# A change to a kernel

A Trainium2 kernel in raw Bass. Each change is traced through the code before it is run; then its result is given, and at the end why.

## The inputs

From the reference program:

~~~python
D_MODEL = 2048
BATCH = 1
SEQ = 256
DEPTH = 1
ATTN_WIDTH = D_MODEL // 2
ATTN_HEAD_DIM = 128
N_ATTN_HEADS = ATTN_WIDTH // ATTN_HEAD_DIM
SSM_WIDTH = D_MODEL - ATTN_WIDTH
SSM_HEAD_DIM = 64
N_SSM_HEADS = SSM_WIDTH // SSM_HEAD_DIM
N_SSM_GROUPS = 2
SSM_HEADS_PER_GROUP = N_SSM_HEADS // N_SSM_GROUPS
D_STATE = 128
SSM_CONV = 4
SSM_CHUNK = 256
SSM_CONV_CH = SSM_WIDTH + 2 * N_SSM_GROUPS * D_STATE
MOBA_BLOCK = 256
MOBA_TOPK = 3
MOBA_Q_CHUNK = 32
REL_BUCKETS = 32
REL_MAX_DIST = 128
FFN_DIM = 5632
FFN_CONV = 3
IN_COLS = 3 * ATTN_WIDTH + 2 * SSM_WIDTH + 2 * N_SSM_GROUPS * D_STATE + N_SSM_HEADS
EPS = 1e-6
GRID_W = 64
MEM_LEN = 256
NA_HEADS = 8
NA_HEAD_DIM = 128
NA_WIDTH = NA_HEADS * NA_HEAD_DIM
NA_ROWS_MAX = 8
NA_COLS = 16
MLA_HEADS = 8
MLA_Q_RANK = 512
MLA_KV_RANK = 256
MLA_NOPE_DIM = 128
MLA_ROPE_DIM = 64
MLA_V_DIM = 128
MLA_QK_DIM = MLA_NOPE_DIM + MLA_ROPE_DIM
MLA_WIDTH = MLA_HEADS * MLA_V_DIM
ROPE_THETA = 10000.0
Q_BLOCK = 128
X_HEADS = 4
def setup_inputs(seed=0):
    out = dict(first_inputs(seed))
    for name, value in second_inputs(seed + 1).items():
        if name != "x":
            out[name + "_2"] = value
    return out
def setup_inputs(seed=0):
    import zlib
    import numpy as np
    out = dict(_drawn_inputs(seed))
    spreads = {}
    factors = {'norm_mix_g': 2.761,
     'conv_ssm_b': 8.0,
     'd_skip': 4.111,
     'ssm_norm_g': 3.47,
     'norm_ffn_g': 3.278,
     'conv_ffn_b': 8.0,
     'ln_mix_2': 2.926,
     'q_norm_2': 8.0,
     'kv_norm_2': 4.916,
     'na_out_norm_2': 5.122,
     'mla_out_norm_2': 5.479,
     'ln_mem_2': 8.0,
     'mem_norm_2': 8.0,
     'ln_ffn_2': 5.037,
     'final_norm_2': 2.789}
    for name, (base, spread) in spreads.items():
        noise = np.random.default_rng([zlib.crc32(name.encode()), seed]).standard_normal(out[name].shape)
        drawn = base * np.exp(spread * noise) if base else spread * noise
        out[name] = __import__('jax').numpy.asarray(drawn.astype(out[name].dtype))
    for name, factor in factors.items():
        out[name] = (out[name] * factor).astype(out[name].dtype)
    return out
~~~

## The kernel

This version passes the check below. Parts that the changes do not touch are left out, as marked.

~~~python
from contextlib import ExitStack
import numpy as np
import concourse.bass as bass
from concourse import mybir
F32 = mybir.dt.float32
F32R = mybir.dt.float32r
I32 = mybir.dt.int32
ALU = mybir.AluOpType
ACT = mybir.ActivationFunctionType
AX_X = mybir.AxisListType.X
P = 128
D = 2048
S = 256
# ... lines 14 to 16 left out
MASKED = -3.0e38
TILE = 2048
HALF = TILE // 2
RAW = 4
# ... lines 21 to 27 left out
GRID = 64
# ... lines 29 to 36 left out
H0 = {k: 2 * v for k, v in T0.items()}
GROUPS = [("msum", 1), ("xk", 4), ("xv", 4), ("xs", 2), ("dt", 1), ("bz", 3), ("qkv", 6), ("wb", 4), ("wa", 4), ("up", 22), ("down", 2),
          ("wc", 2), ("wq", 1), ("krot", 1), ("wk", 5), ("uq", 3), ("rot", 1), ("ukv", 4), ("wa2", 4),
          ("wb2", 4), ("xq", 4), ("xo", 4), ("gu", 22), ("down2", 2)]
G0, _g = {}, 0
for _name, _n in GROUPS:
    G0[_name] = _g
# ... lines 44 to 50 stand in the diff
for _end, _places in ADA_RINGS:
    for _k in range(_end - _n):
        _i = _k % len(_places)
        _count[_i] += 1
        ADA_AT.append(_places[_i])
        ADA_TURN.append(_count[_i])
        ADA_LAST.append(_user[_i])
# ... lines 58 to 64 stand in the diff
       ("lnmem_g", 16), ("mem_g", 16), ("lnffn_g", 16), ("fin2_g", 16), ("dtb", 16), ("alog", 16)]
V0, _v = {}, 0
# ... lines 67 to 76 left out
NCONST = _c
# ... lines 78 to 84 left out
def al_before(name):
    return AL0[name]
# ... lines 87 to 91 left out
NORM = {_n: _i + 1 for _i, _n in enumerate(["mem", "mix", "mixs", "moba", "ffn", "lnmix", "qkv", "na", "mla",
                                            "lnmem", "lnffn", "fin2"])}
def win2_group(g):
    return G0["wc"] + g if g < 2 else G0["wq"] if g == 2 else G0["wk"] + g - 3
# ... lines 96 to 110 stand in the diff
            return n0 + (n1 - n0) * (h - a) // (b - a)
def block_program(nc, stream, ada, xT, memT, vecs, consts, onehot, relb, rpb_dram, out, rel_small,
                  rel_dram, k_dram, v_dram):
    ctx = ExitStack()
    with ctx:
        def sb(name, shape, dt=F32):
            return ctx.enter_context(nc.sbuf_tensor(name, shape, dt))
        def sem(name):
            return ctx.enter_context(nc.semaphore(name))
        raw = sb("raw", [P, RAW, TILE])
# ... lines 121 to 125 left out
        arena = sb("arena", [P, 15 * 1024])
        work = sb("work", [P, 4096])
        rstd = sb("rstd", [P, 3 * S])
        vec = sb("vec", [P, NVEC])
        con = sb("con", [P, NCONST])
# ... lines 131 to 135 left out
        def region(r, chunks=8, at=0):
# ... lines 137 to 150 left out
        bias = work[:, 0:1024].rearrange("p (r n) -> p r n", r=2)
# ... lines 152 to 160 left out
        def xtok(t, lo, n):
            half, at = lo // 512, lo % 512
            return stage_v[:, lo:lo + n] if t == 0 else v_r[:, half, 512 + at:512 + at + n]
        scratch = arena[:, 14336:15360]
# ... lines 165 to 172 left out
        def over_chunks(row, n):
            return row.unsqueeze(1).broadcast_to([P, n, S])
# ... lines 175 to 182 left out
        def ffn_pair(p):
            return work[:, 2048 + p % 4 * 512:2560 + p % 4 * 512].rearrange("p (c t) -> p c t", t=S)
        def early(k):
            return arena[:, 10240 + k * S:10240 + (k + 1) * S]
        def ada_part(p):
# ... lines 188 to 194 stand in the diff
        ada_landed = [sem(f"ada_landed{i}") for i in range(4)]
        hi_ready, lo_ready = sem("hi_ready"), sem("lo_ready")
        half_used = sem("half_used")
        evac = [sem("evac0"), sem("evac1")]
# ... lines 199 to 203 left out
        tmp_ready, ah_ready, al_ready = sem("tmp_ready"), sem("ah_ready"), sem("al_ready")
# ... lines 205 to 208 left out
        bias_landed = [sem("bias_landed0"), sem("bias_landed1")]
# ... lines 210 to 217 left out
        xt_ready, xt_copied, gram_ready, gram_masked = (sem("xt_ready"), sem("xt_copied"),
                                                        sem("gram_ready"), sem("gram_masked"))
# ... lines 220 to 226 stand in the diff
        tok_ps, tok_ready = sem("tok_ps"), sem("tok_ready")
# ... lines 228 to 234 left out
        def const(name, a=0, b=None):
            width = dict(CONST)[name]
            return con[:, C0[name] + a:C0[name] + (width if b is None else b)]
        def acc(G):
            return ps[:, 2 * (G % 2):2 * (G % 2) + 2, :].rearrange("p b (c t) -> p (b c) t", t=S)
        def acc_two(g):
            return ps[:, 4 * (g % 2):4 * (g % 2) + 4, :].rearrange("p c (a t) -> p c a t", t=S)
        def low_sums(g):
            return work[:, 2048 + g % 2 * 1024:3072 + g % 2 * 1024].rearrange("p (c t) -> p c t", t=S)
        def acc_tok(G):
            return ps[:, 2 * (G % 2):2 * (G % 2) + 2, :]
# ... lines 246 to 252 stand in the diff
            return acc(u)[:, 0:chunks, :]
# ... lines 254 to 259 left out
        def _(sp):
            def stream_tile(t, first=False, i=None, step=4):
                if not first:
                    sp.wait_ge(lo_ready, 2 * t - 2 * RAW + 2 if i is None else i * 2 * step + (2 * t - 2 * RAW + 2))
                sp.dma_start(raw[:, t % RAW], stream[t if i is None else i * step + t])\
                  .then_inc(raw_landed[t % RAW], 16)
            def ada_row(n):
                if ADA_LAST[n] is not None:
# ... lines 268 to 303 stand in the diff
            for n in range(issued, 160):
                ada_row(n)
            for t in range(93, 101):
                stream_tile(t)
            with sp.Fori(0, 8) as g:
                for s in range(8):
                    stream_tile(101 + s, i=g, step=8)
                    if s % 2 == 0:
                        n = g * 4 + (160 + s // 2)
                        sp.wait_ge(ada_used, n - 1)
                        sp.dma_start(ada_slot(160 + s // 2 % 2), ada[n]).then_inc(ada_landed[s // 2 % 2], 16)
# ... lines 315 to 329 left out
            for q in range(4):
                sp.wait_ge(out_ready, q + 1)
                sp.dma_start(out[:, 4 * q:4 * q + 4, :], res[:, 4 * q:4 * q + 4, :]).then_inc(s_out, 16)
            sp.wait_ge(s_out, 64)
        @block.gpsimd
        def _(pool):
            pool.memset(ones[:, :], 1.0).then_inc(ones_ready, 1)
            def low_part(h, i=None):
                pool.wait_ge(hi_ready, h + 1 if i is None else i * 8 + (h + 1))
# ... lines 339 to 346 left out
        def _(act):
            def hi(h, base):
# ... lines 349 to 355 stand in the diff
                         raw[:, tile_slot, (base % 2) * HALF:(base % 2 + 1) * HALF]).then_inc(hi_ready, 1)
            def his(base, n, h=None):
                for i in range(n):
                    hi(h, base + i)
            def group_done(halves):
                act.wait_ge(half_used, halves)
# ... lines 362 to 371 left out
            def operand(name, q, at, free):
# ... lines 373 to 375 left out
                act.copy(a_hi[:, at:at + 4, :], tmp_of(k)).then_inc(ah_ready, 1)
            def load_bias(u, kind, h):
                slot = bias[:, u % 2, :]
                if kind == "moba":
                    for qt in range(2):
                        src = bass.AP(rel_dram.tensor, h * P * REL + S - 1 - P * qt, [[REL - 1, P], [1, S]])
                        act.dma_start(slot[:, qt * S:(qt + 1) * S], src).then_inc(bias_landed[u % 2], 16)
                else:
                    for qt in range(2):
                        for a in range(2):
# ... lines 386 to 389 left out
                            act.dma_start(dst.rearrange("p (r c) -> p r c", c=GRID), src)\
                               .then_inc(bias_landed[u % 2], 16)
# ... lines 392 to 407 left out
            def head_operand(u, queries, at, gain, free):
                act.wait_ge(o_ready, u + 1)
                o = ps[:, 6 + u % 2, 0:S]
                act.activation(queries, o, ACT.Square).then_inc(hsq_ready, 1)
# ... lines 412 to 434 stand in the diff
                act.dma_start(dst, stage(g)).then_inc(spill[g % 2], 16)
            def half_out(hs):
                if hs >= 2:
                    act.wait_ge(ada_summed, hs // 2)
                act.wait_ge(ada_used, 16 * hs + 16)
                p = hs % 2
                act.copy(ada_acc[:, p * 1024:(p + 1) * 1024], ada_part(p)).then_inc(acc_out, 1)
# ... lines 442 to 451 left out
            for h in range(2, 64):
# ... lines 453 to 456 left out
                    square2(3, memory[:, 12:16, :])
# ... lines 458 to 475 stand in the diff
                    act.wait_ge(spill[g % 2], 16 * (2 + g // 2))
# ... lines 477 to 548 left out
            def beside(a, b):
                for h in range(a, b):
                    hi(None, h + 3)
                    if h + 1 == H0["wb"]:
                        mixs_high(1)
                    if h + 2 == H0["wb"]:
                        mixs_high(0)
                    if h < H0["wb"] and (h + 1 - hq) % 8 == 0:
                        qkv_out((h - hq) // 8)
# ... lines 558 to 879 left out
        def _(pe):
# ... lines 881 to 961 left out
            def ada_sum(s, bank=7, at=0):
                pe.wait_ge(acc_out, min(2 * s + 2, ADA_PSUM))
                if 2 * s + 2 > ADA_PSUM:
                    pe.wait_ge(ada_used, 32 * (s + 1))
                if s:
                    pe.wait_ge(mod_ready, s)
                for c in range(16):
                    mm = pe.matmul(ps[:, bank, at + c:at + c + 1], ada_acc[:, c * P:(c + 1) * P], ones[:, 0:1],
                                   start=True, stop=True, skip_group_check=True)
                mm.then_inc(ada_summed, 1)
# ... lines 972 to 978 left out
            def transposed(src, o):
                for t in range(2):
                    mm = pe.transpose(o[:, t * P:(t + 1) * P], src[:, t * P:(t + 1) * P], ident)
# ... lines 982 to 988 stand in the diff
            early4 = [early(k) for k in range(4)]
            for n in range(64):
                if n == 7:
# ... lines 992 to 1004 stand in the diff
                else:
                    half_of("N", "xv", n - 32)
            groups("T", "xs", 0, 2, al=al_before("mix"))
# ... lines 1008 to 1027 left out
            def beside(a, b):
                for h in range(a, b):
                    n = h - H0["qkv"]
                    if n < 48:
                        half_of("T" if n < 32 else "N", "qkv", n)
                    else:
                        half_of("T", "wb", n - 48, 4, 8, al_before("mixs") if n < 52 else None)
# ... lines 1035 to 1048 left out
            for g in range(2):
                pe.matmul(ps[:, 4 + g, 0:S], bc_r[:, g, 0:P], bc_r[:, 2 + g, :], start=True, stop=True,
                          skip_group_check=True)
                pe.matmul(ps[:, 4 + g, S:S + P], bc_r[:, g, P:S], bc_r[:, 2 + g, P:S], start=True,
                          stop=True, skip_group_check=True).then_inc(gram_ready, 1)
# ... lines 1054 to 1082 left out
            for h in range(STATE_HEADS):
                if h + 1 < STATE_HEADS:
                    segment(h + 1)
                beside(ssm_until(h), ssm_until(h + 1))
                if h == 12:
                    pe.wait_ge(mod_ready, 4)
                state_out(h)
                if h == 11:
                    pe.wait_ge(y_done, 5)
                    ada_sum(3, 4, S)
            beside(ssm_until(STATE_HEADS), hq + 36)
            row_sums("mixs", (ps[:, 6, 0:S], [early(0)]), (ps[:, 6, S:2 * S], [early(1)]))
            beside(hq + 36, hq + 38)
            def scores(u):
# ... lines 1097 to 1099 left out
                if u == 16:
                    for G in (G0["uq"] + 1, G0["uq"] + 2, G0["ukv"], G0["ukv"] + 1):
                        pe.wait_ge(evac[G % 2], G // 2 + 1)
                    pe.wait_ge(rot_done, 2)
# ... lines 1104 to 1114 left out
            def bank_free(u):
                if u >= 2:
                    pe.wait_ge(al_ready, moba_at(u - 2) + 1 if u < 10 else al_before("na") + u - 9)
# ... lines 1118 to 1145 left out
            for u in range(8):
                if u < 7:
                    scores(u + 1)
                beside(moba_until(2 * u - 1), moba_until(2 * u))
                turn(u)
                beside(moba_until(2 * u), moba_until(2 * u + 1))
# ... lines 1152 to 1166 stand in the diff
            for k in range(3):
                pe.matmul(ps[:, 4, 0:S], ones[:, :], early(k), start=k == 0, stop=False, skip_group_check=True)
            for p in range(2):
# ... lines 1170 to 1173 left out
                for j in range(2 * p, 2 * p + 2):
# ... lines 1175 to 1180 stand in the diff
                half_two(H0["up"] + n, 0, 2 * n, n == 0, n == 7)
# ... lines 1182 to 1185 left out
            def down(name, hs0, within=None):
                G, base = G0[name], H0[name]
                outs = [[acc(G), acc(G + 1)], [acc_b(0), acc_b(1)]]
                sets = [G % 2, (G + 1) % 2]
                def step(half, n, i, first, last):
                    par = n % 2
                    base_n = base + 4 * n
                    pe.wait_ge(hl_ready, hs0 + n + 1 if i is None else i * 2 + (hs0 + n + 1))
# ... lines 1194 to 1389 left out
        def _(dve):
            linked = [0]
            def link(ins):
                linked[0] += 1
                ins.then_inc(dve_step, 1)
            def settle(extra=None):
                dve.wait_ge(dve_step, linked[0] if extra is None else extra + linked[0])
            def chunked(ap):
                return ap.rearrange("p (c t) -> p c t", t=S)
            def ada_row(n):
                hs, k, p = n // 16, n % 16, n // 16 % 2
                if k == 0 and hs >= 2:
                    if hs < ADA_PSUM:
                        dve.wait_ge(acc_out, hs - 1)
                    else:
                        dve.wait_ge(ada_summed, (hs - ADA_PSUM + 1) // 2 + 3)
                dve.wait_ge(ada_landed[ADA_SEM[n]], 16 * ADA_TURN[n])
                a = ada_part(p) if hs < ADA_PSUM else ada_acc[:, p * 1024:(p + 1) * 1024]
                ck = small[:, 16 + k:17 + k]
                if k == 0:
                    ins = dve.tensor_scalar(a, ada_slot(n), ck, None, ALU.mult)
                else:
                    dve.wait_ge(ada_used, n)
                    ins = dve.scalar_tensor_tensor(out=a, in0=ada_slot(n), scalar=ck, in1=a,
                                                   op0=ALU.mult, op1=ALU.add)
                ins.then_inc(ada_used, 1)
            rows_done = [0]
            def ada_rows(until):
                for n in range(rows_done[0], until):
                    ada_row(n)
                rows_done[0] = max(rows_done[0], until)
            def ada_mod(s, bank=7, at=0):
                dve.wait_ge(ada_summed, s + 1)
                sl = ADA_ORDER[s]
                dve.tensor_tensor(mod[:, s, :], ps[:, bank, at:at + 16], col("b_ada", 16 * sl, 16), ALU.add)\
                   .then_inc(mod_ready, 1)
                dve.wait_ge(mod_ready, s + 1)
                if sl in (1, 4):
                    g = col("mix_g" if sl == 1 else "ffn_g", 0, 16)
                    dve.scalar_tensor_tensor(out=mod[:, s, :], in0=mod[:, s, :], scalar=1.0, in1=g,
                                             op0=ALU.add, op1=ALU.mult).then_inc(mod_scaled, 1)
                    dve.wait_ge(mod_scaled, 1 if sl == 1 else 2)
# ... lines 1432 to 1451 left out
            def add_up(k, dst, n=4):
                dve.wait_ge(sq2_ready, k + 1)
                dve.tensor_reduce(dst, sq2(k, n).rearrange("p c t -> p t c"), AX_X, ALU.add).then_inc(sq2_done, 1)
            def parts_ready(k):
                dve.wait_ge(sq2_done, k + 1)
                dve.engine_nop().then_inc(r_ready, 1)
            def low(name, q, at, src):
                dve.wait_ge(ah_ready, al_before(name) + q + 1)
                dve.tensor_tensor(a_lo[:, at:at + 4, :], src, a_hi[:, at:at + 4, :].bitcast(F32),
                                  ALU.subtract).then_inc(al_ready, 1)
# ... lines 1462 to 1465 left out
            def token_scaled(name, q, n):
                if q >= 2:
                    dve.wait_ge(al_ready, al_before(name) + q - 1)
                dve.tensor_tensor(tmp_of(tmp_before(name) + q), res_quad(q), over_chunks(row_a, 4), ALU.mult)\
                   .then_inc(xr_ready, 1)
            def out_rows(dst, G, row, halves, n=4):
                dve.wait_ge(half_used, halves)
                dve.tensor_tensor(dst, acc(G)[:, 0:n, :], over_chunks(row, n), ALU.mult).then_inc(evac[G % 2], 1)
            def tok_copy(i, n):
                dve.wait_ge(tok_ps, n)
                a = S if i or n == 1 else 0
# ... lines 1477 to 1495 stand in the diff
                    src = logit[:, u % 2, :]
                ins = dve.tensor_reduce(neg, src.rearrange("p (q k) -> p q k", q=2), AX_X, ALU.max, negate=True)
                if u >= 16:
                    link(ins)
# ... lines 1500 to 1511 left out
            def head_low(u, at, gain, n):
                dve.wait_ge(ah_ready, n)
                dve.scalar_tensor_tensor(out=a_lo[:, at, :], in0=ps[:, 6 + u % 2, 0:S], scalar=gain,
                                         in1=a_hi[:, at, :].bitcast(F32), op0=ALU.mult, op1=ALU.subtract)\
                   .then_inc(al_ready, 1)
            def heads_sum(n, src, dst):
                dve.wait_ge(hsq_ready, n)
                dve.tensor_reduce(dst, src.rearrange("p c t -> p t c"), AX_X, ALU.add).then_inc(r_ready, 1)
            def residual(q, src, halves, signal, gate=None):
                dve.wait_ge(half_used, halves)
                r = res[:, 4 * q:4 * q + 4, :]
                if gate is None:
                    ins = dve.tensor_tensor(r, src, r, ALU.add)
                else:
                    for j in range(4):
                        ins = dve.scalar_tensor_tensor(out=r[:, j, :], in0=src[:, j, :],
# ... lines 1528 to 1545 left out
            def convolve(dst, src, w, b, taps, signal, extra=None):
# ... lines 1547 to 1549 left out
                for shift in range(1, taps):
                    settle(extra)
                    for c in range(4):
                        ins = dve.scalar_tensor_tensor(out=dst[:, c, shift:S], in0=src[:, c, 0:S - shift],
# ... lines 1554 to 1565 left out
            link(dve.memset(tab_row[:, S:REL], MASKED))
            dve.wait_ge(s_vec, 16)
            dve.tensor_tensor(fin_ln, col("fin_g", 0, 16), col("lnmix_g", 0, 16), ALU.mult)
# ... lines 1569 to 1585 stand in the diff
            G = G0["msum"]
            dve.engine_nop().then_inc(evac[G % 2], 1)
            dve.engine_nop().then_inc(row_ready, 1)
            def boundary(s):
                if s == 0:
# ... lines 1591 to 1601 stand in the diff
                    G = G0["xk"] + g
                    if g >= 2:
# ... lines 1604 to 1617 stand in the diff
            low_of_ring("mix", 1, 4)
            token_scaled("mix", 3, 4)
            low_of_ring("mix", 2, 8)
            low_of_ring("mix", 3, 12)
            hx, hb, hq, hw, ha = H0["xs"], H0["bz"], H0["qkv"], H0["wb"], H0["wa"]
            def rows_to(h):
                ada_rows(rows_by(h))
            dve.wait_ge(s_const, 16)
# ... lines 1626 to 1631 left out
            for t in range(2):
                ins = dve.tensor_tensor(dts[:, 0, 16 * t:16 * t + 16], acc_tok(G)[:, t, 0:16],
# ... lines 1634 to 1664 left out
            for t in range(2):
                ins = dve.scalar_tensor_tensor(out=dts[:, 11, 16 * t:16 * t + 16],
# ... lines 1667 to 1672 left out
            dve.wait_ge(gram_ready, 2)
            for g in range(2):
                dve.tensor_tensor(gram[:, g, 0:S], ps[:, 4 + g, 0:S], tri, ALU.mult)
                ins = dve.tensor_tensor(gram[:, g, S:S + P], ps[:, 4 + g, S:S + P], tri[:, 0:P], ALU.mult)
            ins.then_inc(gram_masked, 1)
            dve.wait_ge(gram_masked, 1)
            def mixing(h):
# ... lines 1680 to 1682 left out
                for t, (a, b) in enumerate([(0, S), (S, S + P)]):
                    ins = dve.scalar_tensor_tensor(out=mix_m[:, h % 2, a:b], in0=ps[:, 6 + h % 2, a:b],
# ... lines 1685 to 1687 left out
            def gate_y(c):
                dve.wait_ge(y_ready, 2 * c + 2)
                o = head_state(c)
                link(dve.scalar_tensor_tensor(out=o, in0=xs_r[:, c, :], scalar=col("dskip", c), in1=o,
                                              op0=ALU.mult, op1=ALU.add))
                settle()
                dve.tensor_tensor(z_r[:, c, :], o, z_r[:, c, :], ALU.mult).then_inc(y_done, 1)
            for h in range(STATE_HEADS):
                mixing(h)
                if h % 2 == 0 and h:
                    gate_y(h // 2 - 1)
                if h == 12:
                    ada_mod(3, 4, S)
                rows_to(ssm_until(h + 1))
            gate_y(7)
            for q in range(2):
                dve.wait_ge(zsq_ready, q + 1)
                link(dve.tensor_reduce(early(q), xs_r[:, 4 * q:4 * q + 4, :].rearrange("p c t -> p t c"), AX_X,
                                       ALU.add))
            settle()
            dve.engine_nop().then_inc(r_ready, 1)
# ... lines 1709 to 1712 left out
            for c in range(8):
                g = c // 4
                ins = dve.scalar_tensor_tensor(out=z_r[:, c, :], in0=z_r[:, c, :], scalar=col("ssm_g", c),
# ... lines 1716 to 1722 left out
            def residual_part(name, q, gate):
                G = G0[name] + q
# ... lines 1725 to 1731 stand in the diff
                    back(u + 1)
# ... lines 1733 to 1749 left out
            dve.engine_nop().then_inc(row_ready, 1)
            residual_part("wb", 3, 2)
            ada_rows(160)
            def wa_out(q, a, b):
                G = G0["wa"] + q
                dve.wait_ge(half_used, ha + 4 * q + 4)
                for j in range(a, b):
                    o = acc(G)[:, j, :]
                    ins = dve.scalar_tensor_tensor(out=o, in0=o, scalar=mod[:, 2, 4 * q + j:4 * q + j + 1],
                                                   in1=row_b, op0=ALU.mult, op1=ALU.mult)
                link(ins)
                settle()
                return dve.tensor_tensor(res_quad(q)[:, a:b, :], acc(G)[:, a:b, :], res_quad(q)[:, a:b, :], ALU.add)
            for q in range(3):
                G = G0["wa"] + q
# ... lines 1765 to 1772 stand in the diff
            wa_out(3, 0, 2).then_inc(last_res, 1)
            link(wa_out(3, 2, 4))
            settle()
            dve.engine_nop().then_inc(last_res, 1)
            dve.engine_nop().then_inc(evac[G % 2], 1)
            v = ps[:, 4, 0:S]
# ... lines 1779 to 1784 stand in the diff
                    ins = dve.scalar_tensor_tensor(out=ffn_pair(p)[:, j, :], in0=res[:, c, :], scalar=mod[:, 3, c:c + 1],
                                                   in1=row_a, op0=ALU.mult, op1=ALU.mult)
                ins.then_inc(fs_ready, 1)
            def ffn_low(p):
                dve.wait_ge(fh_ready, p + 1)
                for j in range(2):
                    c = 2 * p + j
                    ins = dve.scalar_tensor_tensor(out=a_lo[:, c, :], in0=ffn_pair(p)[:, j, :], scalar=mod[:, 4, c:c + 1],
# ... lines 1793 to 1802 left out
            def both_sums(g, n, i=None):
                dve.wait_ge(lc_ready, n + 1 if i is None else i * 2 + (n + 1))
                o = acc_two(g)[:, :, 0, :]
                dve.tensor_tensor(o, o, low_sums(g), ALU.add).then_inc(two_added, 1)
                dve.wait_ge(two_added, n + 1 if i is None else i * 2 + (n + 1))
            def up_conv(g, i=None, extra=None):
                G = G0["up"] + g
                both_sums(g, g, i)
                if g >= 2:
                    dve.wait_ge(hid_ready, g - 1 if i is None else i * 2 + (g - 1))
# ... lines 1813 to 1818 left out
            def up_gate(g, i=None):
                base = 3 + g + 1
                dve.wait_ge(silu_ready, base if i is None else i * 2 + base)
# ... lines 1822 to 1824 left out
            def last_slice_rows(i):
                for s in range(4):
# ... lines 1827 to 1830 left out
                    dve.scalar_tensor_tensor(out=a, in0=ada_slot(160 + s % 2),
                                             scalar=small[:, bass.ds(i * 2 + (16 + s // 2), 1)], in1=a,
                                             op0=ALU.mult, op1=ALU.add).then_inc(ada_used, 1)
# ... lines 1834 to 1858 left out
            def residual_row(q, src, halves, signal, count, row):
# ... lines 1860 to 1863 left out
                dve.tensor_tensor(res_quad(q), res_quad(q), t, ALU.add).then_inc(signal, 1)
                dve.wait_ge(signal, count)
# ... lines 1866 to 1897 left out
            for q in range(4):
                ins = dve.tensor_tensor(res_quad(q), res_quad(q), over_chunks(row_c, 4), ALU.mult)
            link(ins)
            out_rows(ckv_r[:, 4:7, :], win2_group(1), row_a, hw2 + 16, 3)
            tok_copy(0, 2)
            add_up(K0["qkv"], part(0))
# ... lines 1904 to 1920 stand in the diff
            dve.engine_nop().then_inc(row_ready, 1)
# ... lines 1922 to 1934 left out
            def side(i):
                if i == 2:
                    low("qkv", 0, 8, ckv_r[:, 0:4, :])
                if i == 3:
                    dve.wait_ge(ah_ready, al_before("qkv") + 2)
                    dve.tensor_tensor(a_lo[:, 12:14, :], ckv_r[:, 4:6, :], a_hi[:, 12:14, :].bitcast(F32),
                                      ALU.subtract).then_inc(al_ready, 1)
# ... lines 1942 to 1944 left out
                if i == 9:
# ... lines 1946 to 1953 stand in the diff
                if i == 20:
                    mix_out("wa2", 0, row_a)
                if i == 22:
                    mix_out("wa2", 1, row_a)
                if i == 26:
                    mix_out("wa2", 2, row_a)
                if i == 30:
                    mix_out("wa2", 3, row_a)
# ... lines 1962 to 1967 stand in the diff
                    front(u + 1)
                back(u)
                side(2 * (u - 8))
# ... lines 1971 to 1976 stand in the diff
                    v = ps[:, 6, S:2 * S]
                    dve.wait_ge(al_ready, al_before("na") + 9)
                    means("na", (v, 1024))
                    root(v, ps[:, 6, 0:S], row_a)
                    dve.engine_nop().then_inc(row_ready, 1)
# ... lines 1982 to 2045 left out
            def swiglu(g, i=None):
                G, base = G0["gu"] + g, 25 + g + 1
# ... lines 2048 to 2075 left out
            for c in range(16):
                ins = dve.scalar_tensor_tensor(out=res[:, c, :], in0=res[:, c, :], scalar=col("fin2_g", c),
# ... lines 2078 to 2093 left out
def _constants():
    p = np.arange(P)
    tri = (p[:, None] <= np.arange(S)[None, :]).astype(np.float32)
    after = (p[:, None] > p[None, :]).astype(np.float32)
# ... lines 2098 to 2100 left out
    cos, sin = np.tile(np.cos(ang), (4, 1)), np.tile(np.sin(ang), (4, 1))
    rot = np.zeros((P, P), np.float32)
# ... lines 2103 to 2110 left out
    window = np.where((k >= start[:, None]) & (k < start[:, None] + 16), 0.0, MASKED)
    consts = np.concatenate([tri, after, ident, cos, sin, rot, window], axis=1).astype(np.float32)
# ... lines 2113 to 2119 left out
def _layout(a):
# ... lines 2121 to 2132 left out
    stream = np.concatenate([
# ... lines 2134 to 2160 left out
    consts, onehot = _constants()
# ... lines 2162 to 2165 left out
def kernel(**inputs):
# ... lines 2167 to 2173 left out
    scratch = [nc.dram_tensor(n, s, F32).ap() for n, s in
# ... lines 2175 to 2180 left out
~~~

## The check

Each version is built for the chip and then run in the instruction-level simulator with its race detector on. The run must end, and the outputs must be finite and agree with the reference within bounds. A version can fail by a data race, a semaphore race, a deadlock, NaN or inf, wrong values, a read of memory that it has not written, or a refusal by the build. The simulator fills memory that was never written with NaN and refuses most reads of bytes that still belong to an earlier tile.

## Change 1, to the kernel above

~~~diff
--- before.py
+++ after.py
@@ -44,7 +44,7 @@
     _g += _n
 ADA_ORDER = [1, 0, 2, 4, 3, 5]
 ADA_PSUM = 7
-ADA_RINGS = [(80, [13312, 14336, 8192, 9216]), (112, [13312, 14336, 0, 1024]), (140, [13312, 14336]),
+ADA_RINGS = [(80, [13312, 14336, 8192, 9216]), (112, [13312, 14336, 0, 1024]), (144, [13312, 14336, 10240, 15360]),
              (160, [13312, 14336, 6144, 7168]), (192, [13312, 14336])]
 ADA_AT, ADA_TURN, ADA_LAST, ADA_SEM = [], [], [], []
 _count, _user, _n = [0] * 4, [None] * 4, 0
@@ -58,7 +58,7 @@
         ADA_SEM.append(_i)
         _user[_i] = _n + _k
     _n = _end
-ADA_Z, ADA_Q, ADA_X = 80, 112, 140
+ADA_Z, ADA_Q, ADA_X = 80, 112, 144
 VEC = [("c", 16), ("b_ada", 96), ("mix_g", 16), ("attn_g", 8), ("ssm_g", 8), ("cs_w", 48),
        ("cs_b", 12), ("dskip", 8), ("ffn_g", 16), ("cf_b", 88), ("cf_w", 264),
        ("fin_g", 16), ("lnmix_g", 16), ("q_g", 4), ("kv_g", 2), ("na_g", 8), ("mla_g", 8),
@@ -96,15 +96,16 @@
 BESIDE2 = {**{_i: [H0["win2"] + 56 + _i] for _i in range(8)},
            8: [H0["uq"], H0["uq"] + 1], 9: [H0["uq"] + 2, H0["uq"] + 3], 10: [H0["uq"] + 4, H0["uq"] + 5],
            11: ["rot", H0["ukv"]], **{_i: [H0["ukv"] + _i - 11] for _i in range(12, 18)},
-           18: [H0["wa2"] + 3, H0["wa2"] + 4], **{_i: [H0["wa2"] + _i - 14] for _i in range(19, 32)}}
+           18: [H0["wa2"] + 3], 19: [H0["wa2"] + 4], 20: [H0["wa2"] + 5, H0["wa2"] + 6],
+           **{_i: [H0["wa2"] + _i - 14] for _i in range(21, 32)}}
 def ssm_until(h):
     return H0["qkv"] + 6 + 26 * h // 16
 def moba_until(i):
     if i < 8:
         return H0["qkv"] + 40 + i + 1
     return H0["wb"] + 12 * (i - 7) // 8
-ROW_POINTS = [(-1, 2), (56, 64), (64, 68), (92, 98), (105, 112), (110, 112), (129, 128), (133, 128), (164, 160),
-              (186, 160)]
+ROW_POINTS = [(-1, 0), (3, 2), (58, 64), (62, 66), (92, 98), (105, 112), (111, 112), (138, 144), (142, 144),
+              (164, 160), (186, 160)]
 def rows_by(h):
     for (a, n0), (b, n1) in zip(ROW_POINTS, ROW_POINTS[1:]):
         if a <= h <= b:
@@ -188,7 +189,7 @@
             return ps[:, 4 + 2 * p:6 + 2 * p, :].rearrange("p b n -> p (b n)")
         def stage(g):
             return arena[:, 4096 + g % 2 * 1024:5120 + g % 2 * 1024]
-        s_const, s_vec = sem("s_const"), sem("s_vec")
+        s_const, s_vec, first_landed = sem("s_const"), sem("s_vec"), sem("first_landed")
         s_res = [sem(f"s_res{q}") for q in range(4)]
         s_mem = [sem(f"s_mem{q}") for q in range(4)]
         raw_landed = [sem(f"raw_landed{i}") for i in range(RAW)]
@@ -220,7 +221,7 @@
         seg_ready, seg_summed, decay_ready, m_ready, y_ready, y_done = (
             sem("seg_ready"), sem("seg_summed"), sem("decay_ready"), sem("m_ready"),
             sem("y_ready"), sem("y_done"))
-        rot_ready, rot_done = sem("rot_ready"), sem("rot_done")
+        rot_ready, rot_done, win_added = sem("rot_ready"), sem("rot_done"), sem("win_added")
         out_ready, s_out = sem("out_ready"), sem("s_out")
         sq2_ready, sq2_done = sem("sq2_ready"), sem("sq2_done")
         r_ready, r_summed, row_ready = sem("r_ready"), sem("r_summed"), sem("row_ready")
@@ -246,7 +247,8 @@
         def acc_b(c):
             return ps[:, 4 + 2 * c:6 + 2 * c, :].rearrange("p b (c t) -> p (b c) t", t=S)
         def ada_slot(n):
-            return arena[:, ADA_AT[n]:ADA_AT[n] + 1024]
+            at = ADA_AT[n] - 15360
+            return arena[:, ADA_AT[n]:ADA_AT[n] + 1024] if at < 0 else work[:, 3072 + at:4096 + at]
         def head_out(u, chunks):
             if chunks == 1:
                 return ps[:, 6 + u % 2:7 + u % 2, 0:S]
@@ -268,36 +270,39 @@
                     sp.wait_ge(ada_used, ADA_LAST[n] + 1)
                 if n == ADA_Z:
                     sp.wait_ge(sq2_done, 4)
+                if ADA_AT[n] == 10240 and n < ADA_Q + 4:
+                    sp.wait_ge(gram_ready, 2)
+                if ADA_AT[n] == 15360 and n < ADA_Q + 4:
+                    sp.wait_ge(al_ready, al_before("mix") + 4)
                 if n == ADA_X:
                     sp.wait_ge(r_ready, NORM["mixs"])
                 sp.dma_start(ada_slot(n), ada[n]).then_inc(ada_landed[ADA_SEM[n]], 16)
             def mem_quad(q):
                 sp.dma_start(region(0, 16)[:, 4 * q:4 * q + 4, :], memT[:, 4 * q:4 * q + 4, :])\
                   .then_inc(s_mem[q], 16)
+            sp.dma_start(raw[:, 0, 0:HALF], stream[0][:, 0:HALF]).then_inc(first_landed, 16)
             mem_quad(0)
-            stream_tile(0, True)
+            sp.dma_start(raw[:, 0, HALF:TILE], stream[0][:, HALF:TILE]).then_inc(raw_landed[0], 16)
             mem_quad(1)
+            stream_tile(1, True)
             mem_quad(2)
-            stream_tile(1, True)
             mem_quad(3)
+            stream_tile(2, True)
+            stream_tile(3, True)
             ada_row(0)
             ada_row(1)
-            stream_tile(2, True)
-            ada_row(2)
-            ada_row(3)
-            stream_tile(3, True)
-            issued = 4
+            issued = 2
             for t in range(4, T0["up"]):
                 if t == T0["dt"]:
                     sp.wait_ge(lo_ready, 2 * t - 2 * RAW + 2)
                     sp.dma_start(raw[:, t % RAW, 0:2 * P], stream[t][:, 0:2 * P]).then_inc(raw_landed[t % RAW], 16)
                 else:
                     stream_tile(t)
-                if 12 <= t < 16:
-                    q = t - 12
+                if 14 <= t < 18:
+                    q = t - 14
                     sp.dma_start(res[:, 4 * q:4 * q + 4, :], xT[:, 4 * q:4 * q + 4, :]).then_inc(s_res[q], 16)
                 done = rows_by(max(2 * t - 9, -1))
-                until = min(160, done + (4 if done + 4 <= ADA_Q or done >= ADA_X else 2))
+                until = min(160, done + 4)
                 for n in range(issued, until):
                     ada_row(n)
                 issued = max(issued, until)
@@ -349,7 +354,10 @@
                 n = base if h is None else h + base
                 tile_slot = (base // 2) % 4
                 count = 16 * (base // 8 + 1)
-                act.wait_ge(raw_landed[tile_slot], count if h is None else h * 2 + count)
+                if h is None and base == 0:
+                    act.wait_ge(first_landed, 16)
+                else:
+                    act.wait_ge(raw_landed[tile_slot], count if h is None else h * 2 + count)
                 if h is not None or base >= SLOTS:
                     act.wait_ge(half_used, n - SLOTS + 1)
                 act.copy(w_hi[:, base % 4],
@@ -412,23 +420,22 @@
                 act.wait_ge(half_used, free)
                 act.activation(a_hi[:, at, :], o, ACT.Copy, scale=gain).then_inc(ah_ready, 1)
             act.dma_start(vec[:, :], vecs).then_inc(s_vec, 16)
-            act.dma_start(con[:, :], consts).then_inc(s_const, 16)
             act.dma_start(tab_hot, onehot).then_inc(rel_landed, 16)
             act.dma_start(tab_rel, relb).then_inc(rel_landed, 16)
             act.wait_ge(s_vec, 16)
             act.activation(small[:, 16:32], col("c", 0, 16), ACT.Silu).then_inc(c_ready, 1)
             memory = region(0, 16)
+            his(0, 1)
             for q in range(4):
                 act.wait_ge(s_mem[q], 16)
                 if q >= 2:
                     act.wait_ge(al_ready, q - 1)
                 gained(tmp_of(q), memory[:, 4 * q:4 * q + 4, :], lambda j: col("mem_g", 4 * q + j)).then_inc(tmp_ready, 1)
                 operand("mem", q, 4 * q, 0)
-                if q < 2:
-                    his(2 * q, 2)
+                his(1 + q, 1)
             square2(0, memory[:, 0:4, :])
             square2(1, memory[:, 4:8, :])
-            his(4, 1)
+            act.dma_start(con[:, :], consts).then_inc(s_const, 16)
             def spill_out(g, dst):
                 G = G0["xk"] + g
                 act.wait_ge(evac[G % 2], G // 2 + 1)
@@ -458,18 +465,17 @@
                 if h == 6:
                     act.wait_ge(rel_row, 1)
                     act.dma_start(rel_small, tab_row).then_inc(scr_stored, 16)
-                if h in (25, 27, 29, 31):
-                    q = (25, 27, 29, 31).index(h)
+                if h in (29, 31, 33, 35):
+                    q = (29, 31, 33, 35).index(h)
                     act.wait_ge(s_res[q], 16)
                     square2(K0["mix"] + q, res_quad(q))
                 if h in (10, 18, 26, 34):
                     spill_out((h - 10) // 8, k_dram[(h - 10) // 8])
-                if h in (14, 29, 43, 57):
-                    half_out((14, 29, 43, 57).index(h))
-                if h in (40, 48, 56):
-                    g = (h - 40) // 8
-                    xv_out = g
-                    group_done(h)
+                if h in (20, 34, 48, 59):
+                    half_out((20, 34, 48, 59).index(h))
+                if h in (44, 50, 57):
+                    g = (44, 50, 57).index(h)
+                    group_done(40 + 8 * g)
                     G = G0["xv"] + g
                     if g == 0:
                         act.wait_ge(tok_ready, 1)
@@ -982,7 +988,6 @@
                 mm.then_inc(tok_ps, 1)
             ident = const("ident")
             pe.wait_ge(ones_ready, 1)
-            pe.wait_ge(s_const, 16)
             pe.wait_ge(rel_landed, 32)
             pe.matmul(ps[0:8, 1, 0:S], tab_rel, tab_hot[:, 0:S],
                       start=True, stop=True).then_inc(rel_ps, 1)
@@ -992,13 +997,14 @@
                     row_sums("mem", (ps[:, 0, 0:S], early4))
                 if n == 8:
                     pe.wait_ge(rel_row, 1)
-                if n == 38:
+                if n == 40:
+                    pe.wait_ge(s_const, 16)
                     pe.wait_ge(acc_out, 2)
                     row_sums("mix", (ps[:, 6, 0:S], early4))
                     pe.wait_ge(row_ready, 1)
                     transposed(row_c, ps[:, 7, S:2 * S])
                     ada_sum(0)
-                if n == 59:
+                if n == 60:
                     ada_sum(1)
                 if n < 32:
                     half_of("T", "xk", n, al=al_before("mem") if n < 8 else None)
@@ -1152,15 +1158,13 @@
                 if u:
                     values(u - 1)
             values(7)
-            beside(moba_until(15), moba_until(15) + 2)
+            beside(moba_until(15), moba_until(15) + 3)
             pe.wait_ge(exp_done, 8)
             row_sums("moba", (ps[:, 5, 0:S], [early(0)]))
-            beside(moba_until(15) + 2, H0["wa"])
+            beside(moba_until(15) + 3, H0["wa"])
             for n in range(16):
                 if n < 4:
                     al_quad(moba_at(2 * n + 1) + 1)
-                if n == 4:
-                    ada_sum(4)
                 half_of("T", "wa", n, 4, 0)
             pe.wait_ge(row_ready, 2)
             pe.wait_ge(r_ready, NORM["ffn"])
@@ -1175,6 +1179,7 @@
                     mm = pe.matmul(ps[:, 4, 0:S], ones[:, :], sq2(K0["ffn"] + 3)[:, j, :], start=False, stop=j == 3,
                                    skip_group_check=True)
             mm.then_inc(r_summed, 1)
+            ada_sum(4)
             for n in range(8):
                 pe.wait_ge(fl_ready, n + 1)
                 wait_half(H0["up"] + n)
@@ -1477,19 +1482,21 @@
                 dve.tensor_copy(small[:, 40 + 4 * i:42 + 4 * i],
                                 ps[:, 7, a:a + S].rearrange("p (t n) -> p t n", t=2)[:, :, 0]).then_inc(tok_ready, 1)
                 dve.wait_ge(tok_ready, n)
+            def windowed(u):
+                dve.wait_ge(bias_landed[u % 2], 128 + 64 * ((u - 8) // 2 + 1))
+                b3 = bias[:, u % 2, :].rearrange("p (r c) -> p r c", c=GRID)
+                dve.tensor_tensor(b3, b3, const("window").unsqueeze(1).broadcast_to([P, 8, GRID]), ALU.add)\
+                   .then_inc(win_added, 1)
             def front(u):
                 dve.wait_ge(s_ready, u + 1)
                 src = ps[:, 4 + u % 2, :]
                 neg = small[:, 4 * (u % 2):4 * (u % 2) + 2]
                 if u < 16:
-                    landed = 32 * (u // 2 + 1) if u < 8 else 128 + 64 * ((u - 8) // 2 + 1)
-                    dve.wait_ge(bias_landed[u % 2], landed)
                     b = bias[:, u % 2, :]
-                    if u >= 8:
-                        b3 = b.rearrange("p (r c) -> p r c", c=GRID)
-                        link(dve.tensor_tensor(b3, b3, const("window").unsqueeze(1).broadcast_to([P, 8, GRID]),
-                                               ALU.add))
-                        settle()
+                    if u < 8:
+                        dve.wait_ge(bias_landed[u % 2], 32 * (u // 2 + 1))
+                    else:
+                        dve.wait_ge(win_added, u - 7)
                     link(dve.scalar_tensor_tensor(out=logit[:, u % 2, :], in0=src, scalar=HD ** -0.5, in1=b,
                                                   op0=ALU.mult, op1=ALU.add))
                     settle()
@@ -1569,17 +1576,14 @@
             dve.wait_ge(c_ready, 1)
             for q in range(4):
                 low_of_ring("mem", q, 4 * q)
-            ada_rows(2)
             add_up(0, early(0))
             add_up(1, early(1))
-            ada_rows(4)
             dve.wait_ge(rel_ps, 1)
             settle()
             dve.tensor_copy(tab_row[:, 0:S], ps[0:8, 1, 0:S]).then_inc(rel_row, 1)
             add_up(2, early(2))
             add_up(3, early(3))
             parts_ready(3)
-            ada_rows(rows_by(6))
             v, u = ps[:, 0, 0:S], ps[:, 0, S:2 * S]
             means("mem", (v, D))
             root(v, u, row_c)
@@ -1591,11 +1595,10 @@
                     parts_ready(7)
                     means("mix", (ps[:, 6, 0:S], D))
                     root(ps[:, 6, 0:S], ps[:, 6, S:2 * S], row_a)
+                    ada_rows(46)
                 ada_mod(s)
                 if s == 0:
                     tok_copy(0, 1)
-                    token_scaled("mix", 0, 1)
-                    token_scaled("mix", 1, 2)
             for h in range(7, 64):
                 if h % 8 == 0 and h <= 32:
                     g = h // 8 - 1
@@ -1604,14 +1607,17 @@
                         dve.wait_ge(spill[g % 2], 16)
                     st = stage(g).rearrange("p (c t) -> p c t", t=S)
                     out_rows(st, G, row_c, h)
-                if h in (26, 28, 30, 32):
-                    q = (h - 26) // 2
+                if h in (30, 32, 34, 36):
+                    q = (h - 30) // 2
                     add_up(K0["mix"] + q, early(q))
-                if h == 38:
+                if h == 40:
                     boundary(0)
-                if h == 59:
+                if h == 60:
                     boundary(1)
                 ada_rows(rows_by(h))
+                if h in (45, 48):
+                    q = (45, 48).index(h)
+                    token_scaled("mix", q, q + 1)
                 if h == 62:
                     low_of_ring("mix", 0, 0)
                     token_scaled("mix", 2, 3)
@@ -1725,7 +1731,6 @@
                 residual(q, acc(G), H0[name] + 4 * q + 4, evac[G % 2], gate)
             front(0)
             back(0)
-            rows_to(moba_until(-1))
             for u in range(8):
                 if u < 7:
                     front(u + 1)
@@ -1765,8 +1770,6 @@
                 wa_out(q, 0, 4).then_inc(evac[G % 2], 1)
                 if q:
                     add_up(K0["ffn"] + q - 1, early(q - 1))
-                else:
-                    ada_mod(4)
             add_up(K0["ffn"] + 2, early(2))
             parts_ready(10)
             G = G0["wa"] + 3
@@ -1779,6 +1782,7 @@
             means("ffn", (v, D))
             dve.engine_nop().then_inc(sq2_done, 1)
             root(v, ps[:, 4, S:2 * S], row_a)
+            ada_mod(4)
             def ffn_scaled(p):
                 for j in range(2):
                     c = 2 * p + j
@@ -1904,17 +1908,21 @@
             add_up(K0["qkv"] + 1, part(1), n=2)
             parts_ready(21)
             out_rows(q_r[:, 0:4, :], win2_group(2), row_a, hw2 + 24)
-            def rotated(n, G, chunks, a, b):
+            def rotated(n, G, chunks):
+                sc = scratch[:, 0:chunks * S].rearrange("p (c t) -> p c t", t=S)
+                dve.wait_ge(rot_ready, n)
+                dve.tensor_tensor(sc, acc(G)[:, 0:chunks, :], over_chunks(const("sin"), chunks), ALU.mult)\
+                   .then_inc(evac[G % 2], 1)
+                dve.wait_ge(evac[G % 2], G // 2 + 1)
+            def turned_by(n, chunks, a, b):
                 sc = scratch[:, 0:chunks * S].rearrange("p (c t) -> p c t", t=S)
                 x = ckv_r[:, a:b, :]
-                dve.wait_ge(rot_ready, n)
-                link(dve.tensor_tensor(sc, acc(G)[:, 0:chunks, :], over_chunks(const("sin"), chunks), ALU.mult))
                 link(dve.tensor_tensor(x, x, over_chunks(const("cos"), chunks), ALU.mult))
                 settle()
                 dve.tensor_tensor(x, x, sc, ALU.add).then_inc(rot_done, 1)
                 dve.wait_ge(rot_done, n)
-                dve.engine_nop().then_inc(evac[G % 2], 1)
-            rotated(1, G0["krot"], 1, 6, 7)
+            rotated(1, G0["krot"], 1)
+            turned_by(1, 1, 6, 7)
             out_rows(q_r[:, 4:8, :], win2_group(3), row_a, hw2 + 32)
             means("qkv", (ps[:, 6, 0:S], 512), (ps[:, 6, S:2 * S], 256))
             root(ps[:, 6, :], ps[:, 5, :], rstd[:, S:3 * S])
@@ -1946,8 +1954,10 @@
                     out_rows(qn_r[:, 0:4, :], G0["uq"] + 1, row_b, hq2 + 4)
                 if i == 10:
                     out_rows(qn_r[:, 4:8, :], G0["uq"] + 2, row_b, hq2 + 6)
+                if i == 11:
+                    rotated(2, G0["rot"], 4)
                 if i == 12:
-                    rotated(2, G0["rot"], 4, 0, 4)
+                    turned_by(2, 4, 0, 4)
                     out_rows(kn_r[:, 0:4, :], G0["ukv"], row_c, hk2 + 1)
                 if i == 13:
                     out_rows(kn_r[:, 4:8, :], G0["ukv"] + 1, row_c, hk2 + 2)
@@ -1962,6 +1972,8 @@
             def late_low(u):
                 h = u - 8
                 head_low(u, h, head_gain(h), al_before("na") + h + 1)
+            windowed(8)
+            windowed(9)
             front(8)
             for u in range(8, 24):
                 if u < 23:
@@ -1971,6 +1983,8 @@
                 side(2 * (u - 8) + 1)
                 if u > 8:
                     late_low(u - 1)
+                if u < 14:
+                    windowed(u + 2)
                 if u == 16:
                     heads_sum(16, q_r, part(0))
                 if u == 17:
~~~

### Trace

**Step 1. The diff, hunk by hunk.**
- `ADA_RINGS`, `ADA_X`: rows 112–143 rotate over four places, 13312, 14336, 10240 (the `early` area) and 15360.
- `BESIDE2`, `ROW_POINTS`: new interleaving of halves in the second block; new count of ada rows per half in the first.
- Semaphores `first_landed` and `win_added` are new.
- `ada_slot`: place 15360 means `work[:, 3072:4096]`.
- SP: waits on `gram_ready` and on `al_ready`; the first tile is split; load order changes; lookahead is always 4.
- ACT: `con` load later; `his`, `square2`, `half_out`, xv spill points moved.
- PE: `s_const` wait, mix sums and `ada_sum(0)` to n = 40, `ada_sum(1)` to 60, `ada_sum(4)` after the ffn sums.
- DVE: boundaries at 40 and 60, `ada_rows(46)`, `token_scaled` at 45 and 48, `rows_to(moba_until(-1))` removed, `ada_mod(4)` moved, `rotated` split, `windowed` added.

**Step 2. Constants.** Halves come out as xk 0, xv 32, xs 64, dt 80, bz 82, qkv 106, wb 154, wa 170, up 186. The last fits `(186, 160)` and the loop from tile 93. `ssm_until(h)` = 112 + 26h//16, ending at 138.

**Step 3. First tile.** Half 0 waits `first_landed` 16. Half 1 has `tile_slot` 0 and count 16, met by the second DMA's increment on `raw_landed[0]`. Each semaphore has one DMA in flight here, so a full 16 means landed data. Half 0 reads only columns 0:1024, which the first DMA wrote.

**Step 4. Early rows.** Can ACT at h = 20 meet `half_out(0)`? DVE reaches `rows_by(17)` = 2 + 62·14//55 = 17, above 16. `half_out(1)` at 34 needs 32 rows, and `rows_by(30)` = 2 + 30 = 32. `half_out(3)` at 59 needs 64, which is `rows_by(58)`. None needs a later PE half.

**Step 5. Boundary 0.** PE at n = 40 waits `s_const`, then `acc_out` 2, given at ACT h = 34. It then uses banks 6 and 7. `ada_rows(46)` on DVE stays in hs = 2, whose part is banks 4 and 5. Row 45 is issued at t = 24, where `rows_by(39)` = 42 gives `until` 46. `stream_tile(24)` needs `lo_ready` 42; with PE stopped at half 40, `w_hi`'s four slots still let halves up to 43 be prepared. ACT's `tok_ready` wait at h = 44 comes after those. This boundary proceeds.

**Step 6. `con`.** `ident` is read by PE only after its moved `s_const` wait, and DVE's printed `dve.wait_ge(s_const, 16)` precedes its later uses. The relative-bias matmul reads `tab_rel` and `tab_hot`, still covered by `rel_landed` 32.

**Step 7. New places for rows 112–143.** Row 114 is first at 10240. SP reaches it at t = 57 (`rows_by(105)` = 112, `until` 116) and waits `gram_ready` 2. Tiles to 57 give halves to 115; PE issues the gram products before `beside(ssm_until(0), ...)`, that is, before half 112. No circle there. The row at 10240 used last is 142, and DVE rewrites `early(0)` only after `rows_to(138)` = 144 rows. Other tenants of `work[:, 3072:4096]` in the state phase are in left-out lines.

Turn counts: place 0 of the ring receives 20, 8, 8 and 4 rows by row 159. `ADA_TURN` follows them; the wait in `last_slice_rows` is left out.

**Step 8. Accumulators past PSUM.** With `ADA_PSUM = 7`, rows of hs ≥ 7 accumulate in `ada_acc`. Row 128 is hs = 8, k = 0, p = 0, and executes

`dve.wait_ge(ada_summed, (hs - ADA_PSUM + 1) // 2 + 3)`,

which is (8 − 7 + 1)//2 + 3 = 4. `ada_summed` rises once per `ada_sum`, so 4 means that `ada_sum(3, 4, S)` is complete. PE issues it in the state loop:

`if h == 11: pe.wait_ge(y_done, 5); ada_sum(3, 4, S)`.

The fifth `y_done` is from `gate_y(4)`, called by DVE at its h = 10 (`h // 2 - 1` = 4).

Question: at which DVE h does row 128 now come? The call is `rows_to(ssm_until(h + 1))` and the segment is (111, 112)–(138, 144):
- h = 0: `ssm_until(1)` = 113, rows 112 + 64//27 = 114.
- h = 7: `ssm_until(8)` = 125, rows 112 + 448//27 = 128, so the last row is 127.
- h = 8: `ssm_until(9)` = 112 + 234//16 = 126, rows 112 + 480//27 = 129, so row 128 runs.

At h = 8 DVE has run `mixing(8)` and `gate_y(3)`, so `y_done` is 4. It then waits `ada_summed` 4. PE can go on only while DVE supplies masked matrices; `mixing(9)`, `mixing(10)` and `gate_y(4)` stand behind the blocked wait. Even if PE could reach h = 11, its `y_done` 5 would fail.

**Step 9. Is there another supplier?** `ada_sum(0)` and `(1)` are at n = 40 and 60; `ada_sum(2)` is left out, but `ada_sum(3)` itself waits `mod_ready` 3, so it is the fourth. `ada_sum(4)` is later still. No printed hunk moves the h == 11 call or the formula in `ada_row`. The old points (110, 112), (129, 128), (133, 128) gave `rows_by(131)` = 128 at DVE h = 11, keeping row 128 until after `ada_mod(3, 4, S)` at h = 12. The new line has no such flat part. The circle closes: DVE h = 8 → `ada_summed` 4 → PE h = 11 → `y_done` 5 → DVE h = 10.

The VectorE queue is strict FIFO by the Trainium skill's PSUM page, so the later `gate_y` cannot overtake the wait.

**Step 10. Remaining places.** `ada_sum(4)` and `ada_mod(4)` both move behind the ffn norm, PE after `r_summed` and DVE after `root`, a consistent order. `windowed(8)` and `windowed(9)` precede `front(8)`; `windowed(u + 2)` for u = 8..13 gives counts 3..8, and `front(u)` waits u − 7. `windowed(u+2)` follows `front(u+1)` and reads the bias slot once its own load has landed. `rotated(2, ...)` keeps its sine product in `scratch` from side 11 to side 12; its last reader `turned_by` settles first.

**Step 11. Weighing.** The cycle in step 8 depends on no timing and rests on printed lines. A clash in `work[:, 3072:4096]` is only possible, its tenants being unseen. The forecast is a hang in the state-space head loop, with DVE waiting at row 128.

Verdict before the run: it deadlocks (chance of passing: 4 in 100).

### Result

The version deadlocked.

~~~text
DeadlockException: Deadlock detected!
simulate(): machine quiescent with 17 timeline(s) still parked — deadlock:
  Core 0: PE waits for DVE, DVE waits for PE.
  The program has branches, so an instruction said to be still to come may never run.
  Core 0: PE is stuck at I-7111 (Matmult, kernel.py:1084): m_ready (Sem168) is 9 and must be >= 10. DVE I-16669 (TensorScalarPtr, kernel.py:1690) would add 1, but comes 4 instructions after I-16664, where DVE is stuck; 6 more instructions would add to it.
  Core 0: DVE is stuck at I-16664 (EventSemaphore, just before kernel.py:1415): ada_summed (Sem127) is 3 and must be >= 4. PE I-7225 (Matmult, kernel.py:975) would add 1, but comes 105 instructions after I-7111, where PE is stuck; 2 more instructions would add to it.
  Core 0: ACT is stuck at I-1658 (Activation, kernel.py:583): seg_summed (Sem166) is 11 an
~~~

## Trying a fix

Steps 8 and 9 found this: DVE's `ada_summed` 3, needing 4, is row 128's wait. PE, with `m_ready` 9 of 10, lacks `mixing(9)`. A repair must end at exactly 128 rows at `rows_by(131)`, which `ada_sum(3, 4, S)` needs, and, while rows 112–143 keep the change's four places, still reach 144 at 138.

~~~diff
--- before.py
+++ after.py
@@ -105,5 +105,5 @@
         return H0["qkv"] + 40 + i + 1
     return H0["wb"] + 12 * (i - 7) // 8
-ROW_POINTS = [(-1, 0), (3, 2), (58, 64), (62, 66), (92, 98), (105, 112), (111, 112), (138, 144), (142, 144),
+ROW_POINTS = [(-1, 0), (3, 2), (58, 64), (62, 66), (92, 98), (105, 112), (111, 112), (131, 128), (138, 144), (142, 144),
               (164, 160), (186, 160)]
 def rows_by(h):
~~~

DVE h = 11 now ends at 112 + 16·20//20 = 128 rows, so PE's `ada_used` 128 is met, and row 128 first comes at h = 12, behind `ada_mod(3, 4, S)`. The later slope is steeper: row 143 is issued at t = 73, which needs `lo_ready` 140, within the halves PE can run before `state_out(15)`. Row 144 still waits only for `mixs`. Unseen tenants of `work[:, 3072:4096]` and the wait in `last_slice_rows` remain risks. Chance of passing: 73 in 100.

The patched version passed the check.

The run confirms that the fault is cured, in the simulator and not on a chip; it does not test each hunk alone. The "must" holds only while PE's `h == 11` call and DVE's `h == 12` call stay; moving that pair is another place. "Exactly" is too strict: for this wait, at most 128 rows at `rows_by(129)`, which is DVE's h = 10, and at least 128 at `rows_by(131)` are enough on the printed lines. A row 128 at DVE h = 11 would stand behind `mixing(11)` and rows 112 to 127, the last that `ada_sum(3, 4, S)` needs from DVE. "Row 144 still waits only for `mixs`" is wrong: it also waits `ada_used` 141. "within the halves PE can run" guesses at left-out lines. The change's even row slope is given up.

## Why change 1 failed

The rule that decides the case comes from the code: a wait never ends when its supplier on another engine needs a signal from an instruction that stands after that wait in the same in-order queue. Before the change, the flat stretch of `ROW_POINTS` from 129 to 133 kept row 128 behind the signals that PE needs for `ada_sum(3, 4, S)`, by schedule alone; the accumulator's reuse itself is protected by the wait on `ada_summed`, which the change leaves as it was. The skill's strict FIFO for VectorE and program-order matmuls mean that a chip would hang as well (not run).

The trace in hindsight. The forecast was right, and step 8 decided it. The message shows PE stopped at `m_ready`, the first of the two barriers the trace names; the `y_done` wait was not reached. Step 9 relied on left-out lines for `ada_sum(2)`, which the count of 3 supports; step 8 assumed the `m_ready` lines of `mixing`. Step 1, though it says "hunk by hunk", leaves out PE's move of the moba sums to `moba_until(15) + 3`, and no later step checks it. The step 7 doubt over `work[:, 3072:4096]` is settled for the simulator only: the patched version still uses place 15360 in the ring of rows 112–143.

To carry over. When an interpolated schedule of side work changes, find each row whose wait depends on another engine, compute the loop trip at which it now runs, and check that the other engine's signal needs nothing that stands after that row in the same queue.
